# Transformer stack: gated mixing, MLPs, convolution module and attention over 256 tokens

A Trainium2 kernel in raw Bass, and a series of changes to it. Each change is traced through the code, then its result is given.

The kernel streams 153 weight units through a ring of four slots. The sync engine loads `raw`, the scalar engine rounds it into `hi`, the vector engine writes the residual into `lo`, and the tensor engine forms three products per unit; `raw_landed`, `hi_made`, `lo_made` and `used` order these steps. The activations `X` stay in SBUF. Each norm sums squares, builds a diagonal of inverse roots, transposes `X` through PSUM with it, and splits the result into `hTh` and `hTl`, counted by `tr_done`, `hT_hi` and `hT_lo`. The MLPs run most of their hidden chunks in loops in which the scalar engine applies relu, GpSimd squares, and the scalar and vector engines split the result for the second product.

## The inputs

The reference program's inputs, by name, type and shape:

~~~text
x: float32 [1, 256, 1024]
w_in: float32 [1, 1024, 5376]
w_pool: float32 [1, 4, 64, 64]
pool_scale: float32 [1, 256]
gm_gain: float32 [1, 256]
w_spatial: float32 [1, 4, 128, 128]
b_spatial: float32 [1, 4, 128]
w_br_sb: float32 [1, 512, 1024]
w_br_pool: float32 [1, 256, 1024]
w_br_gm: float32 [1, 256, 1024]
w_out: float32 [1, 1024, 1024]
g_mix_pre: float32 [1, 1024]
g_mix_post: float32 [1, 1024]
g_ff_pre: float32 [1, 1024]
g_ff_post: float32 [1, 1024]
w_ff_in: float32 [1, 1024, 4096]
w_ff_out: float32 [1, 4096, 1024]
c_2: float32 [1, 1024]
ada_w_2: float32 [2, 1024, 6144]
ada_b_2: float32 [2, 6144]
mix_norm_g_2: float32 [2, 1024]
mlp_norm_g_2: float32 [2, 1024]
conv_w_in_2: float32 [1, 1024, 2048]
conv_b_in_2: float32 [1, 2048]
conv_dw_2: float32 [1, 31, 1024]
conv_dw_b_2: float32 [1, 1024]
conv_ln_g_2: float32 [1, 1024]
conv_ln_b_2: float32 [1, 1024]
conv_w_out_2: float32 [1, 1024, 1024]
conv_b_out_2: float32 [1, 1024]
attn_w_qkv_2: float32 [1, 1024, 3072]
attn_q_norm_g_2: float32 [1, 64]
attn_k_norm_g_2: float32 [1, 64]
attn_w_o_2: float32 [1, 1024, 1024]
mlp_w1_2: float32 [2, 1024, 4096]
mlp_w2_2: float32 [2, 4096, 1024]
~~~

## The kernel

This version passes the check below. Parts that the changes do not touch are left out, as marked.

~~~python
from contextlib import ExitStack
import numpy as np
import concourse.bass as bass
from concourse import mybir
ALU = mybir.AluOpType
ACT = mybir.ActivationFunctionType
AX = mybir.AxisListType
F32 = mybir.dt.float32
F32R = mybir.dt.float32r
I32 = mybir.dt.int32
P = 128
SEQ = 256
TT = SEQ // P
D = 1024
KT = D // P
UNIT = 2048
RING = 4
EPS = 1e-6
RSQRT_MAGIC = 1597463007.0
GELU_2C = 2.0 * float(np.sqrt(2.0 / np.pi))
GELU_A = 0.044715
HD = 64
SB_HEADS = 8
AT_HEADS = 16
TAPS = 31
PAD = TAPS - 1
SCALE = HD ** -0.5
NEG = -1e30
FAR = -3e37
WINDOWS = (2, 4, 8, 16)
U_Q, U_K, U_V, U_PU, U_GV, U_GATE = 0, 2, 4, 6, 8, 9
U_BR = 21
U_OUT = 25
U_MLP = (29, 73, 121)
U_CIN, U_COUT = 61, 69
U_QKV, U_WO = 105, 117
N_UNITS = 153
C_ID, C_ONE, C_TRI, C_M01, C_KEEP, C_NEG, C_DIST, C_END = 0, 128, 256, 384, 512, 640, 768, 1152
PARAMS = {}
# ... lines 40 to 44 left out
N_MISC = _at
PARAMS["ada_b"] = (128, 96)
PARAMS["conv_dw"] = (256, TAPS * KT)
N_PCOL = 256 + TAPS * KT
# ... lines 49 to 66 left out
def build_kernel(nc, x, w_in, w_pool, pool_scale, gm_gain, w_spatial, b_spatial, w_br_sb, w_br_pool,
# ... lines 68 to 73 left out
    with ctx:
        size = [(nc.sbuf_base + 63) // 64 * 64]
        def nbytes(shape):
            return 4 * int(np.prod(shape[1:]))
        def place(name, shape, dt=F32):
            at = size[0]
            size[0] += (nbytes(shape) + 31) // 32 * 32
            return nc.alloc_sbuf_tensor_at(name, shape, dt, offset=at)
        def area(name, n):
            start = size[0]
            size[0] += n
            def at(tile, offset, shape, dt=F32):
                assert offset + nbytes(shape) <= n, (name, tile)
                return nc.alloc_sbuf_tensor_at(tile, shape, dt, offset=start + offset)
            return at
        raw = place("raw", [P, RING, UNIT])
        hi = place("hi", [P, RING, UNIT], F32R)
        lo = place("lo", [P, RING, UNIT], F32R)
        X = place("X", [P, TT, D])
        hTh = place("hTh", [P, KT, SEQ], F32R)
        hTl = place("hTl", [P, KT, SEQ], F32R)
        hid_area = area("hid", 16384)
        cst = place("cst", [P, C_END])
        pcol = place("pcol", [P, N_PCOL])
        modT = place("modT", [P, 96])
        cond = place("cond", [P, 16])
        stat = place("stat", [P, 352])
        zero_r = place("zero_r", [P, P], F32R)
        qk_gain = place("qk_gain", [P, 2])
        ada_area = area("ada", 16384)
        row_area = area("rows", 12288)
        acc_area = area("acc", 2048)
        big = area("big", 33792)
        assert size[0] <= nc.sbuf_usable_end
        hidh = hid_area("hidh", 0, [P, 8, SEQ], F32R)
        hidl = hid_area("hidl", 8192, [P, 8, SEQ], F32R)
        ada_raw = ada_area("ada_raw", 0, [P, 2, 4, 512])
        ada_acc = acc_area("ada_acc", 0, [P, 512])
        row_a = row_area("row_a", 0, [P, D])
        row_b = row_area("row_b", 4096, [P, D])
        row_c = row_area("row_c", 8192, [P, D])
        diag_n = big("diag_n", 0, [P, TT, P])
        junk_act = big("junk_act", 1024, [P, TT, 2, 512])
        junk_dve = big("junk_dve", 9216, [P, 512])
        y_tmp = big("y_tmp", 12288, [P, D])
        relu = big("relu", 16384, [P, 4 * SEQ])
        sqr = big("sqr", 20480, [P, 4 * SEQ])
        lo_tmp = big("lo_tmp", 24576, [P, 2, 2, SEQ])
        prow = big("prow", 16384, [P, 4, P])
        wsrow = big("wsrow", 18432, [P, 4, P])
        gate = big("gate", 0, [P, 6, TT, 512])
        qT = big("qT", 24576, [P, 4, SEQ])
        kT = big("kT", 28672, [P, 4, SEQ])
        gm_row = big("gm_row", 20480, [P, SEQ])
        vS = ada_area("vS", 0, [P, TT, 512])
        sbt = ada_area("sbt", 4096, [P, 2, 3, 384])
        gt = ada_area("gt", 4096, [P, 3, 512])
        gv = ada_area("gv", 13312, [P, TT, SEQ])
        wpd = big("wpd", 21504, [P, 2, P])
        wsT = row_area("wsT", 0, [P, 4, P])
        pp = row_area("pp", 2048, [P, 2, 16 + SEQ])
        pa = row_area("pa", 4224, [P, 2, 16 + SEQ])
        pb = row_area("pb", 6400, [P, 2, 16 + SEQ])
        gu = row_area("gu", 8576, [P, 2, SEQ])
        bsp = row_area("bsp", 10624, [P, 2, P])
        inv = big("inv", 22528, [P, 2, SEQ])
        u_pad = big("u_pad", 0, [P, KT, PAD + SEQ])
        cacc = big("cacc", 9152, [P, KT, SEQ])
        cxc = big("cxc", 17344, [P, KT, SEQ])
        csg = big("csg", 25536, [P, 2, 2, SEQ])
        cmr = big("cmr", 29632, [P, 2, SEQ])
        cmv = acc_area("cmv", 0, [P, 2, SEQ])
        Qs = big("Qs", 0, [P, TT, D])
        Ks = big("Ks", 8192, [P, TT, D])
        Vs = big("Vs", 16384, [P, TT, D])
        aS = hid_area("aS", 0, [P, 3, 2, 384])
        aT = hid_area("aT", 9216, [P, 2, 2, 384])
        qT2 = ada_area("qT2", 0, [P, KT, SEQ])
        kT2 = ada_area("kT2", 8192, [P, KT, SEQ])
        ps = ctx.enter_context(nc.psum_tensor("ps", [P, 8, 512], F32))
# ... lines 154 to 160 left out
        def par(name, j=0, n=1):
            at = PARAMS[name][0] + j
            return pcol[:, at:at + n]
        def sem(name):
            return ctx.enter_context(nc.semaphore(name))
        raw_landed = [sem(f"raw_landed{i}") for i in range(RING)]
        hi_made = sem("hi_made")
        lo_made = sem("lo_made")
        used = sem("used")
        ada_landed = [sem(f"ada_landed{i}") for i in range(2)]
        ada_step = sem("ada_step")
# ... lines 172 to 254 left out
        def split_hi(act, n, slot):
            act.wait_ge(raw_landed[slot], n_landed(n, slot))
            nc.scalar.activation(hi[:, slot], raw[:, slot], ACT.Copy).then_inc(hi_made, 1)
        def n_landed(n, slot):
            return (n - slot) * (16 // RING) + 16
        def split_lo(dve, n, slot):
            dve.wait_ge(hi_made, n + 1)
            nc.vector.tensor_tensor(lo[:, slot], raw[:, slot], hi[:, slot].bitcast(F32),
                                    ALU.subtract).then_inc(lo_made, 1)
        def act_step(act, u, i=None, j=None):
            act.wait_ge(used, u + 1)
            if not isinstance(u, int) or u + RING < N_UNITS:
                split_hi(act, u + RING, slot_of(u, j))
        def dve_step(dve, u, j=None):
            if not isinstance(u, int) or u + RING < N_UNITS:
                split_lo(dve, u + RING, slot_of(u, j))
        def slot_of(u, j):
            return (u if j is None else j) % RING
        def load(sp, n, src, j=None):
            slot = slot_of(n, j)
            if not isinstance(n, int) or n >= RING:
                sp.wait_ge(lo_made, n - (RING - 1))
            dst = raw[:, slot].rearrange("p (k n) -> p k n", k=src.shape[1])
            sp.dma_start(dst, src).then_inc(raw_landed[slot], 16)
        def rows3(w):
            return w.rearrange("(k p) n -> p k n", p=P)
        def unit_w(pe, u, j, act_h, act_l, k0, bank, first, nk=4):
# ... lines 282 to 285 left out
            for ct in range(UNIT // nk // P):
                o = ps[:, bank + ct // 2, (ct % 2) * SEQ:(ct % 2 + 1) * SEQ]
                c = slice(ct * P, (ct + 1) * P)
                for k in range(nk):
                    mm(pe, o, wh[:, k, c], act_h[:, k0 + k], first and k == 0 and ct % 2 == 0)
                    mm(pe, o, wh[:, k, c], act_l[:, k0 + k])
                    last = mm(pe, o, wl[:, k, c], act_h[:, k0 + k])
            last.then_inc(used, 1)
        def mm(pe, o, lhs, rhs, start=False):
            return nc.tensor.matmul(o, lhs, rhs, start=start, stop=False, skip_group_check=True)
        def unit_x(pe, u, j, act_h, act_l, k0, outs, first, nk=4, cols=512, final=False):
            slot = slot_of(u, j)
            pe.wait_ge(lo_made, u + 1)
            wh = hi[:, slot].rearrange("p (k n) -> p k n", k=nk)
            wl = lo[:, slot].rearrange("p (k n) -> p k n", k=nk)
            parts = UNIT // nk // cols
            for tt in range(TT):
                t = slice(tt * P, (tt + 1) * P)
                for c in range(parts):
                    o = outs(tt, c)
                    n = slice(c * cols, (c + 1) * cols)
                    for k in range(nk):
                        mm(pe, o, act_h[:, k0 + k, t], wh[:, k, n], first and k == 0)
                        mm(pe, o, act_l[:, k0 + k, t], wh[:, k, n])
                        last = mm(pe, o, act_h[:, k0 + k, t], wl[:, k, n])
                if final and tt == 0:
                    last.then_inc(tile0_done, 1)
            last.then_inc(used, 1)
        def transposes(pe, src, ready, diag=None):
            pe.wait_ge(*ready)
            for k in range(KT):
                for tt in range(TT):
                    o = tr_bank(k)[:, tt * P:(tt + 1) * P]
                    if diag is None:
                        last = nc.tensor.transpose(o, src(tt, k), ident)
                    else:
                        last = nc.tensor.matmul(o, src(tt, k), diag[:, tt], start=True, stop=True)
                if k % 2:
                    last.then_inc(tr_done, 1)
        def tr_bank(k):
            return ps[:, 4 + k // 2, (k % 2) * SEQ:(k % 2 + 1) * SEQ]
        def hT_act(act, fill, b, scale, bias, mod=None):
            for k in range(KT):
                act.wait_ge(tr_done, 4 * fill + k // 2 + 1)
                if mod is not None and k % 2:
                    if k > 3:
                        act.wait_ge(hT_lo, 8 * b + k - 3)
                    nc.scalar.activation(lo_tmp[:, 1, k // 2 % 2], tr_bank(k), ACT.Identity, bias=bias(k),
                                         scale=scale(k)).then_inc(hT_full, 1)
                nc.scalar.activation(hTh[:, k], tr_bank(k), ACT.Identity, bias=bias(k),
                                     scale=scale(k)).then_inc(hT_hi, 1)
        def hT_dve(dve, fill, b, scale, bias, mod=None):
            for k in range(KT):
                if k % 2 == 0:
                    dve.wait_ge(hT_hi, 8 * b + k + 2)
                if scale is None:
                    nc.vector.tensor_tensor(hTl[:, k], tr_bank(k), hTh[:, k].bitcast(F32),
                                            ALU.subtract).then_inc(hT_lo, 1)
                elif bias is None:
                    nc.vector.scalar_tensor_tensor(out=hTl[:, k], in0=tr_bank(k), scalar=scale(k),
                                                   in1=hTh[:, k].bitcast(F32), op0=ALU.mult,
                                                   op1=ALU.subtract).then_inc(hT_lo, 1)
                else:
                    if k % 2:
                        dve.wait_ge(hT_full, 4 * mod + k // 2 + 1)
                    else:
                        link(dve, nc.vector.tensor_scalar(lo_tmp[:, 0, k // 2 % 2], tr_bank(k), scale(k), bias(k),
                                                          ALU.mult, ALU.add))
                    tmp = lo_tmp[:, k % 2, k // 2 % 2]
                    nc.vector.tensor_tensor(hTl[:, k], tmp, hTh[:, k].bitcast(F32),
                                            ALU.subtract).then_inc(hT_lo, 1)
        links = {"dve": 0, "act": 0, "pool": 0}
        def link(dve, ins):
            links["dve"] += 1
            ins.then_inc(dve_chain, 1)
            dve.wait_ge(dve_chain, links["dve"])
        def link_act(act, ins):
            links["act"] += 1
            ins.then_inc(act_chain, 1)
            act.wait_ge(act_chain, links["act"])
        def link_pool(pool, ins):
            links["pool"] += 1
            ins.then_inc(pool_chain, 1)
            pool.wait_ge(pool_chain, links["pool"])
        def rsqrt(dve, y, ss, v, a, n, ss2=None):
            if ss2 is None:
                link(dve, nc.vector.tensor_scalar(a, ss, 1.0 / n, EPS, ALU.mult, ALU.add))
            else:
                link(dve, nc.vector.scalar_tensor_tensor(out=a, in0=ss, scalar=EPS, in1=ss2, op0=ALU.add,
                                                         op1=ALU.add))
            nc.vector.tensor_scalar(y.bitcast(I32), a.bitcast(I32), 1, None,
                                    ALU.logical_shift_right).then_inc(dve_chain, 1)
            links["dve"] += 1
            link(dve, nc.vector.tensor_scalar(v, a, -0.5, None, ALU.mult))
            link(dve, nc.vector.tensor_scalar(y.bitcast(I32), y.bitcast(I32), -1.0, RSQRT_MAGIC,
                                              ALU.mult, ALU.add))
            for _ in range(3):
                link(dve, nc.vector.tensor_tensor(a, y, y, ALU.mult))
                link(dve, nc.vector.tensor_tensor(a, a, v, ALU.mult))
                link(dve, nc.vector.scalar_tensor_tensor(out=y, in0=a, scalar=1.5, in1=y, op0=ALU.add,
                                                         op1=ALU.mult))
        N_SS, N_Y, N_A, N_V = stat[:, 0:2], stat[:, 8:10], stat[:, 16:18], stat[:, 24:26]
        def halves(t, tt):
            return t[:, tt, 0:512], t[:, tt, 512:D]
        def ss_col(post, c, tt=0, n=1):
            at = 4 * post + 2 * c + tt
            return stat[:, at:at + n]
        def rstd_col(post, tt=0, n=1):
            at = 8 + 2 * post + tt
            return stat[:, at:at + n]
        def rstd(dve, post, tt=0, n=1):
            at = 2 * post + tt
            rsqrt(dve, rstd_col(post, tt, n), ss_col(post, 0, tt, n), stat[:, 24 + at:24 + at + n],
                  stat[:, 16 + at:16 + at + n], D, ss_col(post, 1, tt, n))
        def norm_act(act, norm, fill, b, free, scale, bias, mod=None):
            def square_x(tt, c):
                nc.scalar.activation(junk_act[:, tt, c], halves(X, tt)[c], ACT.Square,
                                     scale=D ** -0.5, accum_out=ss_col(0, c, tt)).then_inc(ss_act, 1)
            if norm == 0:
                act.wait_ge(x_in, 16)
            elif norm > 2:
                act.wait_ge(x_half, 2 * (norm - 2))
                square_x(0, 0)
                square_x(1, 0)
                act.wait_ge(x_ver, 2 * norm - 1)
                square_x(0, 1)
            if norm <= 2:
                if norm:
                    act.wait_ge(x_ver, 2 * norm - 1)
                square_x(0, 0)
                square_x(0, 1)
                if norm:
                    act.wait_ge(x_ver, 2 * norm)
                square_x(1, 0)
            if free:
                act_step(act, free - 2)
                act_step(act, free - 1)
            hT_act(act, fill, b, scale, bias, mod)
        def diagonals_dve(dve):
            rstd(dve, 0, 0, TT)
            i2, y2 = ident.unsqueeze(1).broadcast_to([P, TT, P]), rstd_col(0, 0, TT).unsqueeze(2)
            nc.vector.tensor_tensor(diag_n[:], i2, y2.broadcast_to([P, TT, P]), ALU.mult).then_inc(diag_ok, 1)
        def square_last(dve):
            x = halves(X, 1)[1]
            link(dve, nc.vector.scalar_tensor_tensor(out=junk_dve[:], in0=x, scalar=1.0 / D, in1=x, op0=ALU.mult,
                                                     op1=ALU.mult, accum_out=ss_col(0, 1, 1)))
        def norm_dve(dve, norm):
            if norm == 0:
                dve.wait_ge(x_in, 16)
            else:
                dve.wait_ge(x_ver, 2 * norm)
            square_last(dve)
            dve.wait_ge(ss_act, 3 * norm + 3)
            diagonals_dve(dve)
        def dve_inc(s, n=1):
            nc.vector.sem_inc(s, n)
        def norm_pe(pe, norm):
            transposes(pe, lambda tt, k: X[:, tt, k * P:(k + 1) * P],
                       (diag_ok, norm + 1), diag_n)
        def y_bank(tt, c):
            return ps[:, 2 * tt + c]
        def y_half(tt, c):
            return halves((y_tmp, sqr)[tt][:].unsqueeze(1), 0)[c]
        def y_ready(eng, which, last, tt, c):
            if c == 0:
                eng.wait_ge(used, last)
            elif tt == 0:
                eng.wait_ge(tile0_done, which + 1)
            else:
                eng.wait_ge(used, last + 1)
        QUARTERS = ((0, 0), (1, 0), (0, 1), (1, 1))
        def post_act(act, which, last):
            for tt, c in QUARTERS:
                y_ready(act, which, last, tt, c)
                nc.scalar.activation(junk_act[:, tt, c], y_bank(tt, c), ACT.Square,
                                     scale=D ** -0.5, accum_out=ss_col(1, c, tt)).then_inc(ss_post, 1)
        def post_dve(dve, which, last, row):
            for q, (tt, c) in enumerate(QUARTERS):
# ... lines 464 to 467 left out
                if c:
                    rstd(dve, 1, tt)
                    nc.vector.scalar_tensor_tensor(out=X[:, tt], in0=(y_tmp, sqr)[tt][:],
                                                   scalar=rstd_col(1, tt), in1=X[:, tt], op0=ALU.mult,
                                                   op1=ALU.add).then_inc(x_ver, 1)
        def gated_dve(dve, which, last, row, norm=True):
            for tt, c in QUARTERS:
                y_ready(dve, which, last, tt, c)
                y, x = y_half(tt, c), halves(X, tt)[c]
                link(dve, nc.vector.tensor_tensor(y, y_bank(tt, c), row[:, 512 * c:512 * c + 512], ALU.mult))
                ins = nc.vector.tensor_tensor(x, x, y, ALU.add)
                if c == 0:
                    ins.then_inc(x_half, 1)
# ... lines 481 to 493 left out
        def keep_row(act, layer, i):
            act.wait_ge(row_bc, 2 * layer + i + 1)
            nc.scalar.activation((row_a, row_b)[i][:], pair(6).rearrange("p b n -> p (b n)"),
                                 ACT.Copy).then_inc(row_kept, 1)
        def hid(t, c):
            return t[:, 4 * (c % 2):4 * (c % 2) + 4]
        def mlp_pe(pe, m):
            u0 = U_MLP[m]
            pe.wait_ge(hT_lo, 8 * (2, 5, 8)[m] + 4)
            unit_w(pe, u0, None, hTh, hTl, 0, 4, True)
            pe.wait_ge(hT_lo, 8 * (2, 5, 8)[m] + 8)
            if m:
                gate_row(pe, m - 1, 1)
            unit_w(pe, u0 + 1, None, hTh, hTl, 4, 4, False)
            for b in range(4):
                nc.tensor.matmul(ps[:, b, 0:2], zero_r[:], zero_r[:, 0:2], start=True, stop=False,
                                 skip_group_check=True)
            def first(c, u, j, chunk):
                pe.wait_ge(relu_done, chunk)
                unit_w(pe, u, j, hTh, hTl, 0, 4, True)
                unit_w(pe, u + 1, j + 1, hTh, hTl, 4, 4, False)
            def second(par_, u, j, chunk, final=False):
                pe.wait_ge(hid_lo, chunk)
                for h in range(2):
                    unit_x(pe, u + h, j + h, hid(hidh, par_), hid(hidl, par_), 0,
                           lambda tt, c, h=h: y_bank(tt, h), False, final=final and h == 1)
            if m:
                pe.wait_ge(row_kept, 2 * m)
            with nc.tensor.Fori(0, 3, 1) as i:
                n, s = 8 * i + (u0 + 2), u0 + 2
                first(1, n, s, 2 * i + (8 * m + 1))
                second(0, n + 2, s + 2, 2 * i + (8 * m + 1))
                if m < 2:
                    ada_sum(pe, ada_loop(m, i)[0][0])
                first(2, n + 4, s + 4, 2 * i + (8 * m + 2))
                second(1, n + 6, s + 6, 2 * i + (8 * m + 2))
                if m < 2:
                    ada_sum(pe, ada_loop(m, i)[1][0])
            n = u0 + 26
            first(7, n, n, 8 * m + 7)
            second(0, n + 2, n + 2, 8 * m + 7)
            second(1, n + 4, n + 4, 8 * m + 8, True)
        def mlp_act(act, m):
            u0 = U_MLP[m]
            def relu_of(chunk):
                nc.scalar.activation(relu[:], ps[:, 4:6].rearrange("p b n -> p (b n)"),
                                     ACT.Relu).then_inc(relu_done, 1)
            def hi_of(par_, chunk):
                act.wait_ge(sq_done, chunk + 1)
                nc.scalar.activation(hid(hidh, par_).rearrange("p k n -> p (k n)"), sqr[:],
                                     ACT.Copy).then_inc(hid_hi, 1)
            act_step(act, u0)
            if m:
                keep_row(act, m - 1, 1)
            act.wait_ge(used, u0 + 2)
            relu_of(8 * m)
            act_step(act, u0 + 1)
            hi_of(0, 8 * m)
            def body(u, s, js, chunk):
                for j in js:
                    if j % 4 == 1 and j < len(js) - 1:
                        act.wait_ge(used, u + (j + 1))
                        relu_of(chunk + j // 4)
                    act_step(act, u + j, j=s + j)
                    if j % 4 == 1 and j < len(js) - 1:
                        hi_of(1 - j // 4, chunk + j // 4)
            with nc.scalar.Fori(0, 3, 1) as i:
                body(8 * i + (u0 + 2), u0 + 2, range(8), 2 * i + (8 * m + 1))
            body(u0 + 26, u0 + 26, range(4) if m < 2 else range(3), 8 * m + 7)
        def mlp_pool(pool, m):
            def square(chunk, free):
                pool.wait_ge(relu_done, chunk + 1)
                if free:
                    pool.wait_ge(hid_lo, chunk)
                nc.gpsimd.tensor_tensor(sqr[:], relu[:], relu[:], ALU.mult).then_inc(sq_done, 1)
            square(8 * m, m > 0)
            with nc.gpsimd.Fori(1, 8, 1) as c:
                square(c + 8 * m, True)
        ADA_IN = [(0, 0, 6), (1, 0, 7)]
        ADA_QKV = [(18 + q, 1, 6 + q) for q in range(4)]
        ADA_MAP = [[(2, 0, 8), (3, 0, 9)], [(10, 0, 10), (11, 0, 11)], [(22, 1, 10), (23, 1, 11)]]
        def ada_loop(m, i):
            return [(2 * i + (8 * m + 4 + q), m, 2 * i + q) for q in range(2)]
        def ada_load(sp, chunk, h):
            number, layer, c = chunk
            sp.wait_ge(ada_step, number * 8 + (4 * h + 4))
            src = rows3(ada_w_2[layer])[:, 4 * h:4 * h + 4, bass.ds(c * 512, 512)]
            sp.dma_start(ada_raw[:, h], src).then_inc(ada_landed[h], 16)
        def ada_sum(pe, number):
            pe.wait_ge(ada_step, number * 8 + 16)
            pe.wait_ge(ada_kept, number + 1)
            for q in range(4):
                last = nc.tensor.matmul(ps[:, 6, q:q + 1], ada_acc[:, q * P:(q + 1) * P],
                                        ones[:, 0:1], start=True, stop=True)
            last.then_inc(ada_cols, 1)
# ... lines 589 to 600 left out
        def map_dve(dve, first, m):
            for j in range(4):
                ada_unit(dve, ADA_MAP[m][j // 2][0], j % 2)
                if j < 2:
                    dve_step(dve, first + j)
                if j % 2:
                    ada_keep(dve, ADA_MAP[m][j // 2])
        def ada_keep(dve, chunk):
            number, layer, c = chunk
            dve.wait_ge(ada_cols, number + 1)
            at = bass.ds(c * 4 + 48 * layer, 4)
            nc.vector.tensor_tensor(modT[:, at], ps[:, 6, 0:4], ada_bT[:, at], ALU.add).then_inc(ada_kept, 1)
        def mlp_dve(dve, m):
            u0 = U_MLP[m]
            def lo_of(par_, chunk):
                dve.wait_ge(hid_hi, chunk + 1)
                nc.vector.tensor_tensor(hid(hidl, par_).rearrange("p k n -> p (k n)"), sqr[:],
                                        hid(hidh, par_).rearrange("p k n -> p (k n)").bitcast(F32),
                                        ALU.subtract).then_inc(hid_lo, 1)
# ... lines 620 to 638 left out
            def first(n, j, c, h):
                load(sp, n, v1[:, 4 * h:4 * h + 4, bass.ds(c * 512, 512)], j)
            def second(n, j, c, h):
                load(sp, n, v2[:, bass.ds(c * 4, 4), h * 512:h * 512 + 512], j)
# ... lines 643 to 664 left out
        PAIRS = AT_HEADS // 2
        query_tiles = (slice(0, P), slice(P, 384))
        softmax_rows = [(i, c) for c in query_tiles for i in range(2)]
        def s_col(pair_, j, n):
            at = 320 + 16 * (pair_ % 2) + j
            return stat[:, at:at + n]
        def mod_shift(layer, vec, k):
            return modT[:, (layer * 6 + vec) * 8 + k:(layer * 6 + vec) * 8 + k + 1]
        def mod_scale(layer, vec, k):
            return mod_shift(layer, vec + 1, k)
        PAR_SRC = (("g_mix_pre", g_mix_pre), ("g_ff_pre", g_ff_pre), ("mix_g", mix_norm_g_2),
# ... lines 676 to 678 left out
        N_PAR_DMAS = len(PAR_SRC) + 2
        N_MISC_DMAS = 10
        def conv_out_part(dve, k):
            dve.wait_ge(cs_sig, k + 1)
            nc.vector.scalar_tensor_tensor(out=cxc[:, k], in0=cxc[:, k], scalar=par("conv_ln_b", k),
                                           in1=csg[:, k % 2, 0], op0=ALU.add, op1=ALU.mult).then_inc(cs_y, 1)
            dve.wait_ge(hT_hi, 32 + k + 1)
            nc.vector.tensor_tensor(hTl[:, k], cxc[:, k], hTh[:, k].bitcast(F32),
                                    ALU.subtract).then_inc(hT_lo, 1)
        def chunk_bank(g):
            return 2 * (g % 2)
        def pair(bank):
            return ps[:, bank:bank + 2]
        def row(v, n=D):
            return v.partition_broadcast(P)
# ... lines 694 to 715 left out
            def square(first, w):
                for c in range(2):
                    for h in range(2):
                        load(sp, first + 2 * c + h, rows3(w)[:, 4 * h:4 * h + 4, 512 * c:512 * c + 512])
# ... lines 720 to 740 left out
        def _(pe):
# ... lines 742 to 749 left out
            for c, bank in ((0, 0), (1, 2)):
                if c == 0:
                    pe.wait_ge(hT_lo, 4)
                unit_w(pe, 2 * c, None, hTh, hTl, 0, bank, True)
                if c == 0:
                    pe.wait_ge(hT_lo, 8)
                else:
                    ada_sum(pe, 0)
# ... lines 758 to 838 left out
            def square(first, b, m, whole=False):
                for c in range(2):
                    for h in range(2):
                        if c == 0:
                            pe.wait_ge(hT_lo, 8 * b + (8 if whole else 4 * h + 4))
                        unit_x(pe, first + 2 * c + h, None, hTh, hTl, 4 * h,
                               lambda tt, _, c=c: y_bank(tt, c), h == 0, final=c == 1 and h == 1)
                        if h == 1 - c:
                            ada_sum(pe, ADA_MAP[m][c][0])
            square(U_OUT, 1, 0)
            norm_pe(pe, 1)
            mlp_pe(pe, 0)
            norm_pe(pe, 2)
            pe.wait_ge(hT_lo, 32)
            for c in range(4):
                if c >= 2:
                    pe.wait_ge(u_ok, 2 * (c - 1))
                for h in range(2):
                    unit_w(pe, U_CIN + 2 * c + h, None, hTh, hTl, 0, chunk_bank(c) + h, True, nk=8)
                if c == 0:
                    gate_row(pe, 0, 0)
            pe.wait_ge(conv_ok, 1)
            pe.wait_ge(row_kept, 1)
            for k in range(KT):
                last = mm(pe, ps[:, 4, 0:SEQ], ones, cacc[:, k], k == 0)
            last.then_inc(cs_sum, 1)
            pe.wait_ge(cs_sq, 1)
            for k in range(KT):
                last = mm(pe, ps[:, 5, 0:SEQ], ones, cacc[:, k], k == 0)
            last.then_inc(cs_sum, 1)
            square(U_COUT, 4, 1)
            norm_pe(pe, 3)
            mlp_pe(pe, 1)
            norm_pe(pe, 4)
            def qkv(c):
                if c >= 2:
                    pe.wait_ge(qk_kept, c - 1)
                for h in range(2):
                    if c == 0:
                        pe.wait_ge(hT_lo, 48 + 4 * h + 4)
                    unit_x(pe, U_QKV + 2 * c + h, None, hTh, hTl, 4 * h,
                           lambda tt, _: ps[:, chunk_bank(c) + tt], h == 0)
            def qk_transposes(src, first):
                pe.wait_ge(qk_n, 1 + first // 4)
                for f in range(4):
                    if first + f >= 2:
                        pe.wait_ge(qk_T, first + f - 1)
                    for k in (2 * f, 2 * f + 1):
                        for tt in range(TT):
                            at = (k % 2) * SEQ + tt * P
                            last = nc.tensor.transpose(ps[:, 6 + f % 2, at:at + P],
                                                       src[:, tt, k * P:(k + 1) * P], ident)
                    last.then_inc(qk_tr, 1)
            for c in range(4):
                qkv(c)
                if c == 1:
                    pe.wait_ge(row_kept, 3)
                ada_sum(pe, ADA_QKV[c][0])
# ... lines 897 to 905 left out
            for s in range(PAIRS + 3):
# ... lines 907 to 915 left out
                if 2 <= s < PAIRS + 2:
                    k = s - 2
                    pe.wait_ge(s_p, 2 * k + 2)
                    if k == 0:
                        pe.wait_ge(qk_kept, 6)
                    else:
                        pe.wait_ge(s_pT, k)
                    for i in range(2):
# ... lines 924 to 927 left out
                if s >= 3:
                    k = s - 3
                    pe.wait_ge(s_pT, k + 1)
                    if k >= 2:
                        pe.wait_ge(hT_lo, 56 + k - 1)
                    for i in range(2):
                        r, v = slice(HD * i, HD * i + HD), slice((2 * k + i) * HD, (2 * k + i + 1) * HD)
# ... lines 935 to 941 left out
        def _(act):
# ... lines 943 to 981 left out
            def gelu_parts(i, x):
                nc.scalar.activation(gt[:, 0], x, ACT.Square).then_inc(gelu_act, 1)
                act.wait_ge(gelu_dve, 2 * i + 1)
                nc.scalar.activation(gt[:, 1], gt[:, 0], ACT.Sigmoid, scale=GELU_2C).then_inc(gelu_act, 1)
            act.wait_ge(pad_ok, 1)
            nc.scalar.activation(pp[:, :, 16:16 + SEQ], ps[:, 0].rearrange("p (k n) -> p k n", k=2),
                                 ACT.Copy).then_inc(p_kept, 1)
            gelu_parts(0, ps[:, 1])
            act_step(act, 8)
            act.wait_ge(gelu_dve, 2)
            gelu_parts(1, ps[:, 2])
            nc.scalar.preload_act_table_set("natural_log_exp_and_others")
            def softplus(h):
                act.wait_ge(z_done, h + 1)
                if h < 2:
                    act.wait_ge(pool_in, 1)
                else:
                    act.wait_ge(arg_done, h - 1)
                t = sbt[:, h % 2, 0]
                nc.scalar.activation(t, ps[:, 4 + h % 2, 0:384], ACT.Abs, scale=SCALE).then_inc(abs_done, 1)
                act.wait_ge(abs_done, h + 1)
                link_act(act, nc.scalar.activation(t, t, ACT.Exp, scale=-1.0))
                nc.scalar.activation(t, t, ACT.Ln, bias=1.0).then_inc(soft_done, 1)
            def o_split(k, bank, cols):
                nc.scalar.activation(hidh[:, k], ps[:, bank, cols], ACT.Copy).then_inc(o_hi, 1)
            for s in range(12):
                act_step(act, U_GATE + s)
                if s < SB_HEADS:
                    softplus(s)
# ... lines 1011 to 1022 left out
            act.wait_ge(o_val, 1)
            for k in range(2):
                nc.scalar.activation(hidh[:, 6 + k], gt[:, 0, k * SEQ:(k + 1) * SEQ], ACT.Copy).then_inc(o_hi, 1)
            act.wait_ge(mix_done, 1)
            for k in range(2):
                nc.scalar.activation(hidh[:, 4 + k], ps[:, 5, k * SEQ:(k + 1) * SEQ], ACT.Copy,
                                     scale=par("pool_scale", k)).then_inc(o_hi, 1)
            act.wait_ge(gate_kept, 6)
            for g in range(6):
                nc.scalar.activation(gate[:, g], gate[:, g], ACT.Sigmoid).then_inc(gate_sig, 1)
            for u in range(U_BR, U_OUT):
                act_step(act, u)
            act.wait_ge(used, U_BR)
            hT_act(act, 1, 1, lambda k: 1.0, lambda k: 0.0)
            for u in range(U_OUT, U_OUT + 2):
                act_step(act, u)
            post_act(act, 0, U_OUT + 3)
            norm_act(act, 1, 2, 2, U_OUT + 4, lambda k: par("g_ff_pre", k), lambda k: 0.0)
            mlp_act(act, 0)
            post_act(act, 1, U_MLP[0] + 31)
            def mod_norm(norm, fill, b, free, layer, vec):
                act.wait_ge(mod_ok, norm - 1)
                norm_act(act, norm, fill, b, free, lambda k: mod_scale(layer, vec, k),
                         lambda k: mod_shift(layer, vec, k), mod=norm - 2)
            mod_norm(2, 3, 3, U_CIN, 0, 0)
            for c in range(4):
                for h in range(2):
                    act_step(act, U_CIN + 2 * c + h)
                for i in range(2):
                    if c >= 2:
                        act.wait_ge(u_ok, 2 * (c - 2) + i + 1)
                    nc.scalar.activation(csg[:, c % 2, i], ps[:, chunk_bank(c) + 1, i * SEQ:(i + 1) * SEQ],
                                         ACT.Sigmoid, bias=par("conv_b_in", 8 + 2 * c + i)).then_inc(glu_sig, 1)
                if c == 0:
                    keep_row(act, 0, 0)
            act.wait_ge(cs_xc, 1)
            act.wait_ge(cs_sum, 1)
            nc.scalar.activation(cacc[:].rearrange("p k n -> p (k n)"),
                                 cxc[:].rearrange("p k n -> p (k n)"), ACT.Square).then_inc(cs_sq, 1)
            for k in range(KT):
                act.wait_ge(cs_ln, k + 1)
                nc.scalar.activation(csg[:, k % 2, 0], cxc[:, k], ACT.Sigmoid,
                                     bias=par("conv_ln_b", k)).then_inc(cs_sig, 1)
                act.wait_ge(cs_y, k + 1)
                nc.scalar.activation(hTh[:, k], cxc[:, k], ACT.Copy).then_inc(hT_hi, 1)
            for u in range(U_COUT, U_COUT + 2):
                act_step(act, u)
            mod_norm(3, 4, 5, U_COUT + 4, 0, 3)
            mlp_act(act, 1)
            mod_norm(4, 5, 6, U_QKV, 1, 0)
            def keep_qkv(c):
                for h in range(2):
                    act_step(act, U_QKV + 2 * c + h)
                dst = (Qs, Ks, Vs)[c // 2]
                if c < 4:
# ... lines 1078 to 1082 left out
            def keep_T(dst, i, first):
                for f in range(4):
                    act.wait_ge(qk_tr, first + f + 1)
                    nc.scalar.activation(dst[:, 2 * f:2 * f + 2].rearrange("p k n -> p (k n)"),
                                         ps[:, 6 + f % 2], ACT.Copy,
                                         scale=qk_gain[:, i:i + 1]).then_inc(qk_T, 1)
            for c in range(4):
                keep_qkv(c)
# ... lines 1091 to 1097 left out
            for s in range(1, PAIRS + 4):
                if s < PAIRS + 1:
                    k = s - 1
                    act.wait_ge(s_max, k + 1)
                    for j, (i, c) in enumerate(softmax_rows):
                        a = aS[:, k % 3, i, c]
                        nc.scalar.activation(a, a, ACT.Exp, scale=SCALE, bias=s_col(k, 4 + j, 1),
                                             accum_out=s_col(k, 8 + j, 1)).then_inc(s_exp, 1)
                if 2 <= s < PAIRS + 2:
                    k = s - 2
# ... lines 1108 to 1120 left out
        def _(dve):
# ... lines 1122 to 1136 left out
            for u in range(8):
# ... lines 1138 to 1142 left out
                if u == 3:
                    dve.wait_ge(used, 4)
                    nc.vector.tensor_copy(kT[:].rearrange("p k n -> p (k n)"),
                                          pair(2).rearrange("p b n -> p (b n)")).then_inc(kT_kept, 1)
            ada_keep(dve, ADA_IN[1])
            def gelu(i, x, dst):
                dve.wait_ge(gelu_act, 2 * i + 1)
                link(dve, nc.vector.tensor_scalar(gt[:, 0], gt[:, 0], GELU_A, 1.0, ALU.mult, ALU.add))
                nc.vector.tensor_tensor(gt[:, 0], gt[:, 0], x, ALU.mult).then_inc(gelu_dve, 1)
                dve.wait_ge(gelu_act, 2 * i + 2)
                nc.vector.tensor_tensor(dst, gt[:, 1], x, ALU.mult).then_inc(gelu_dve, 1)
# ... lines 1154 to 1179 left out
            def diagonals(t):
                return t.rearrange("p (b n) -> p b n", b=3)[:, 0:3:2, :]
# ... lines 1182 to 1198 left out
            for s in range(12):
                dve_step(dve, U_GATE + s)
                if 1 <= s < SB_HEADS + 1:
                    h = s - 1
                    dve.wait_ge(sfx_done, h + 1)
                    t3 = sbt[:, h % 2, 2]
                    nc.vector.tensor_tensor(t3, t3, ps[:, 6, 0:384], ALU.add).then_inc(arg_done, 1)
                if s < SB_HEADS:
                    log_not(s)
# ... lines 1208 to 1230 left out
            for c in range(2):
                dve_step(dve, U_BR + c)
                dve.wait_ge(used, U_BR + c + 1)
                dve.wait_ge(gate_sig, c + 1)
                link(dve, nc.vector.tensor_tensor(gate[:, c], gate[:, c], pair(2 * c), ALU.mult))
                dve_inc(br_done)
            for b in (1, 2):
                dve_step(dve, U_BR + b + 1)
                dve.wait_ge(used, U_BR + b + 2)
                dve.wait_ge(gate_sig, 6)
                for c in range(2):
# ... lines 1242 to 1258 left out
            def mod_scales(layer, vec):
                sc = (layer * 6 + vec + 1) * 8
                g = par("mix_g" if vec == 0 else "mlp_g", 8 * layer, 8)
                link(dve, nc.vector.scalar_tensor_tensor(out=modT[:, sc:sc + 8], in0=modT[:, sc:sc + 8],
                                                         scalar=1.0, in1=g, op0=ALU.add, op1=ALU.mult))
                dve_inc(mod_ok)
            def mod_hT(fill, b, layer, vec, last):
                hT_dve(dve, fill, b, lambda k: mod_scale(layer, vec, k),
                       lambda k: mod_shift(layer, vec, k), mod=fill - 3)
                for u in (last - 1, last):
                    dve_step(dve, u)
# ... lines 1270 to 1325 left out
            for c in range(6):
# ... lines 1327 to 1332 left out
                if c < 4:
                    dve.wait_ge(qk_sq, c + 1)
                    nc.vector.tensor_reduce(stat[:, 64 + 16 * c:80 + 16 * c].rearrange("p (t h) -> p t h", t=TT),
                                            qsq[:].rearrange("p t (h d) -> p t h d", d=HD), AX.X,
                                            ALU.add).then_inc(qk_ss, 1)
                if c in (1, 3):
                    dve.wait_ge(qk_ss, c + 1)
# ... lines 1340 to 1351 left out
            for s in range(PAIRS + 4):
                if s < PAIRS:
                    if s >= 3:
                        dve.wait_ge(s_tr, s - 2)
                    for i in range(2):
                        dve.wait_ge(s_z, 2 * s + i + 1)
                        slope = float(np.float32(2.0 ** (-8.0 * (2 * s + i + 1) / AT_HEADS))) / SCALE
                        nc.vector.scalar_tensor_tensor(out=aS[:, s % 3, i], in0=dist, scalar=slope,
                                                       in1=ps[:, 4 + 2 * (s % 2) + i, 0:384],
                                                       op0=ALU.mult, op1=ALU.add).then_inc(s_arg, 1)
                    dve.wait_ge(s_arg, 2 * s + 2)
                    for j, c in enumerate(query_tiles):
# ... lines 1364 to 1376 left out
                if s >= 4:
                    k = s - 4
                    dve.wait_ge(hT_hi, 56 + k + 1)
                    nc.vector.tensor_tensor(hTl[:, k], ps[:, k % 2, 0:SEQ], hTh[:, k].bitcast(F32),
                                            ALU.subtract).then_inc(hT_lo, 1)
            map_dve(dve, U_WO, 2)
            mod_scales(1, 3)
# ... lines 1384 to 1409 left out
_INS = ["x", "w_in", "w_pool", "pool_scale", "gm_gain", "w_spatial", "b_spatial", "w_br_sb", "w_br_pool",
# ... lines 1411 to 1414 left out
def kernel(**inputs):
# ... lines 1416 to 1420 left out
    for name in _INS + ["consts", "inv_count"]:
# ... lines 1422 to 1424 left out
        args.append(nc.dram_tensor(f"in_{name}", a.shape, mybir.dt.from_np(a.dtype),
                                   kind="ExternalInput").ap())
    args.append(nc.dram_tensor("out_x", (1, SEQ, D), F32, kind="ExternalOutput").ap())
# ... lines 1428 to 1431 left out
~~~

## The check

Each version is built for the chip and then run in the instruction-level simulator with its race detector on. The run must end, and the outputs must be finite and agree with the reference within bounds. A version can fail by a data race (a PSUM bank conflict among them), a semaphore race, a deadlock, NaN or inf, wrong values, a read of memory that it has not written, or a refusal by the build. The simulator fills memory that was never written with NaN and refuses most reads of bytes that still belong to an earlier tile.

## Change 1, to the kernel above

~~~diff
--- before.py
+++ after.py
@@ -368,17 +368,15 @@
             ins.then_inc(pool_chain, 1)
             pool.wait_ge(pool_chain, links["pool"])
         def rsqrt(dve, y, ss, v, a, n, ss2=None):
-            if ss2 is None:
-                link(dve, nc.vector.tensor_scalar(a, ss, 1.0 / n, EPS, ALU.mult, ALU.add))
-            else:
-                link(dve, nc.vector.scalar_tensor_tensor(out=a, in0=ss, scalar=EPS, in1=ss2, op0=ALU.add,
-                                                         op1=ALU.add))
-            nc.vector.tensor_scalar(y.bitcast(I32), a.bitcast(I32), 1, None,
-                                    ALU.logical_shift_right).then_inc(dve_chain, 1)
-            links["dve"] += 1
-            link(dve, nc.vector.tensor_scalar(v, a, -0.5, None, ALU.mult))
+            if ss2 is not None:
+                link(dve, nc.vector.tensor_tensor(v, ss, ss2, ALU.add))
+                ss = v
+            link(dve, nc.vector.tensor_scalar(v, ss, 1.0 / n, EPS, ALU.mult, ALU.add))
+            link(dve, nc.vector.tensor_scalar(y.bitcast(I32), v.bitcast(I32), 1, None,
+                                              ALU.logical_shift_right))
             link(dve, nc.vector.tensor_scalar(y.bitcast(I32), y.bitcast(I32), -1.0, RSQRT_MAGIC,
                                               ALU.mult, ALU.add))
+            link(dve, nc.vector.tensor_scalar(v, v, -0.5, None, ALU.mult))
             for _ in range(3):
                 link(dve, nc.vector.tensor_tensor(a, y, y, ALU.mult))
                 link(dve, nc.vector.tensor_tensor(a, a, v, ALU.mult))
@@ -400,7 +398,7 @@
         def norm_act(act, norm, fill, b, free, scale, bias, mod=None):
             def square_x(tt, c):
                 nc.scalar.activation(junk_act[:, tt, c], halves(X, tt)[c], ACT.Square,
-                                     scale=D ** -0.5, accum_out=ss_col(0, c, tt)).then_inc(ss_act, 1)
+                                     accum_out=ss_col(0, c, tt)).then_inc(ss_act, 1)
             if norm == 0:
                 act.wait_ge(x_in, 16)
             elif norm > 2:
@@ -418,8 +416,7 @@
                     act.wait_ge(x_ver, 2 * norm)
                 square_x(1, 0)
             if free:
-                act_step(act, free - 2)
-                act_step(act, free - 1)
+                act.wait_ge(used, free)
             hT_act(act, fill, b, scale, bias, mod)
         def diagonals_dve(dve):
             rstd(dve, 0, 0, TT)
@@ -1038,12 +1035,16 @@
                 act_step(act, u)
             post_act(act, 0, U_OUT + 3)
             norm_act(act, 1, 2, 2, U_OUT + 4, lambda k: par("g_ff_pre", k), lambda k: 0.0)
+            for u in range(U_OUT + 2, U_OUT + 4):
+                act_step(act, u)
             mlp_act(act, 0)
             post_act(act, 1, U_MLP[0] + 31)
             def mod_norm(norm, fill, b, free, layer, vec):
                 act.wait_ge(mod_ok, norm - 1)
                 norm_act(act, norm, fill, b, free, lambda k: mod_scale(layer, vec, k),
                          lambda k: mod_shift(layer, vec, k), mod=norm - 2)
+                for u in (free - 2, free - 1):
+                    act_step(act, u)
             mod_norm(2, 3, 3, U_CIN, 0, 0)
             for c in range(4):
                 for h in range(2):
~~~

The change makes `rsqrt` apply 1/n itself, drops the scale from `square_x`, and has `norm_act` wait on `used` before `hT_act` with its callers running `act_step` afterwards. Two things are to be checked: whether every later `split_hi` is still issued once and in unit order, and whether every producer of the sums in `ss_col` uses the scaling that `rsqrt` expects.

`norm_act` no longer steps units; its callers do. The call with `U_OUT + 4` is followed by steps 27 and 28, before `mlp_act` begins at 29. `mod_norm` steps 59 and 60, then 71 and 72, then 103 and 104, then 119 and 120, each between the neighbouring steps of the same queue. Each of these units keeps one `split_hi`, in ascending order.

`rsqrt` now multiplies by `1.0 / n` with n = `D` = 1024, so it expects raw sums. `square_x` delivers them. `post_act` still has `scale=D ** -0.5`, so its two columns already add up to the mean square, and `square_last` still has `scalar=1.0 / D`.

`rstd(dve, 1, tt)` therefore divides by 1024 twice. Where EPS is small beside the result, `rstd_col(1, tt)` is 32 times too large, and it scales the term added to `X` in both tiles. A second fault comes earlier: in tile 1 of a norm, `square_last`'s half of the row all but vanishes from the sum. Neither stops the run, since values are compared only at its end; the inflated post term is the larger error.

Verdict: it gives wrong values.

Result: the version gave wrong values.

~~~text
output 0 (1, 256, 1024): relative error 1.842e+01 (under 2e-2 is asked for); farthest at (0, 125, 623): 211.4642791748047 for 4.002274513244629
~~~

## Change 2, to the kernel above

~~~diff
--- before.py
+++ after.py
@@ -418,8 +418,7 @@
                     act.wait_ge(x_ver, 2 * norm)
                 square_x(1, 0)
             if free:
-                act_step(act, free - 2)
-                act_step(act, free - 1)
+                act.wait_ge(used, free)
             hT_act(act, fill, b, scale, bias, mod)
         def diagonals_dve(dve):
             rstd(dve, 0, 0, TT)
@@ -1038,6 +1037,8 @@
                 act_step(act, u)
             post_act(act, 0, U_OUT + 3)
             norm_act(act, 1, 2, 2, U_OUT + 4, lambda k: par("g_ff_pre", k), lambda k: 0.0)
+            for u in range(U_OUT + 2, U_OUT + 4):
+                act_step(act, u)
             mlp_act(act, 0)
             post_act(act, 1, U_MLP[0] + 31)
             def mod_norm(norm, fill, b, free, layer, vec):
~~~

The change replaces the two `act_step` calls in `norm_act` by a wait on `used`, and adds two `act_step` calls after the `norm_act` call with `U_OUT + 4`. Two things are to be checked: whether `hT_act` overwrites `hTh` only after the matmuls that read it are done, and whether every caller of `norm_act` with a nonzero `free` still issues `split_hi` for both units.

`act_step(act, free - 1)` waited for `used` at `free`, and the new line waits for the same count. The last matmul of a unit increments `used`, and the Trainium skill's TensorE page states that matmuls complete in program order. `hT_act` thus overwrites `hTh` after its readers.

The printed nonzero `free` values are 29, 61, 73 and 105. Only the call with 29 gets its steps back. `mlp_act(act, 0)` ends with step 58, so units 0 to 62 are split and `hi_made` is 63; units 63 and 64 are never split. The eight steps 61 to 68 bring it to 71.

The scalar engine then meets `act.wait_ge(cs_xc, 1)`. Its next step, 69, lies behind that and behind `cs_y`, which `conv_out_part` signals on the vector engine. That queue's `split_lo` of unit 71 waits for 72. Held there, with `conv_out_part` still to come, it leaves `hi_made` at 71, and the load of unit 75 waits for `lo_made` 72. The gap never closes: four `mod_norm` calls drop eight splits, leaving 145, while unit 152 needs 153.

Verdict: it deadlocks.

Result: the version deadlocked.

~~~text
DeadlockException: Deadlock detected!
simulate(): machine quiescent with 17 timeline(s) still parked — deadlock:
  core 0 I-2858: parked on SemWait { wait: SyncWait { sync_type: semaphore, id: 169, ant_name: Some("conv_ok"), wait_mode: sem_ge_imm, wait_value: Some(1), wait_reg: None }, receive_overhead_ns: 12 }
  core 0 I-354: parked on SemWait { wait: SyncWait { sync_type: semaphore, id: 105, ant_name: Some("lo_made"), wait_mode: sem_ge_imm, wait_value: Some(72), wait_reg: None }, receive_overhead_ns: 0 }
  core 0 I-5492: parked on SemWait { wait: SyncWait { sync_type: semaphore, id: 172, ant_name: Some("cs_xc"), wait_mode: sem_ge_imm, wait_value: Some(1), wait_reg: None }, receive_overhead_ns: 4 }
[cut]
~~~

## Change 3, to the kernel above

~~~diff
--- before.py
+++ after.py
@@ -418,8 +418,7 @@
                     act.wait_ge(x_ver, 2 * norm)
                 square_x(1, 0)
             if free:
-                act_step(act, free - 2)
-                act_step(act, free - 1)
+                act.wait_ge(used, free)
             hT_act(act, fill, b, scale, bias, mod)
         def diagonals_dve(dve):
             rstd(dve, 0, 0, TT)
@@ -1044,6 +1043,8 @@
                 act.wait_ge(mod_ok, norm - 1)
                 norm_act(act, norm, fill, b, free, lambda k: mod_scale(layer, vec, k),
                          lambda k: mod_shift(layer, vec, k), mod=norm - 2)
+                for u in (free - 2, free - 1):
+                    act_step(act, u)
             mod_norm(2, 3, 3, U_CIN, 0, 0)
             for c in range(4):
                 for h in range(2):
~~~

The change replaces the two `act_step` calls in `norm_act` by a wait on `used`, and adds two `act_step` calls to `mod_norm` after its `norm_act` call. Two things are to be checked: whether each unit's `split_hi` is issued on every path through `norm_act`, and whether the wait on `used` keeps `hT_act` behind the last matmul that reads the old `hTh`.

`mod_norm` takes over steps 59 and 60, 71 and 72, 103 and 104, 119 and 120. The call with `U_OUT + 4` runs straight into `mlp_act(act, 0)`, so steps 27 and 28 and the splits of units 31 and 32 are gone. Step 26 leaves `hi_made` at 31; `mlp_act` adds steps 29 to 58, thirty more, which makes 61.

`act.wait_ge(used, free)` asks for the count that `act_step(act, free - 1)` asked for. By the Trainium skill's TensorE page matmuls complete in program order, so `hT_act` stays behind the last reader of `hTh`. This place holds.

In `mod_norm(2, 3, 3, U_CIN, 0, 0)` the scalar engine waits for `mod_ok` at 1, and its next split, from step 59, lies behind that wait and all of `norm_act`. `mod_scales` gives `mod_ok` on the vector queue, which also carries `split_lo` of unit 61, waiting for `hi_made` 62. Standing there, the vector engine gives neither `mod_ok` nor the third `diag_ok`, and the load of unit 65 waits for `lo_made` 62. Nothing makes up the shortfall: 151 splits exist, while unit 152 waits for 153.

Verdict: it deadlocks.

Result: the version deadlocked.

~~~text
DeadlockException: Deadlock detected!
simulate(): machine quiescent with 43 timeline(s) still parked — deadlock:
  core 0 I-2437: parked on DeviceAcquire { device: Engine { engine: PE, component: WAIT_STAGE }, role: OTHER, parts: DeviceParts { mask: 65535, mode: 0 } }
  core 0 I-2437: parked on SemWait { wait: SyncWait { sync_type: semaphore, id: 132, ant_name: Some("diag_ok"), wait_mode: sem_ge_imm, wait_value: Some(3), wait_reg: None }, receive_overhead_ns: 29 }
  core 0 I-2438: parked on DeviceAcquire { device: Engine { engine: PE, component: WAIT_STAGE }, role: OTHER, parts: DeviceParts { mask: 65535, mode: 0 } }
  core 0 I-2439: parked on DeviceAcquire { device: Engine { engine: PE, component: WAIT_STAGE }, role: OTHER, parts: DeviceParts { mask: 65535, mode: 0 } }
[cut]
~~~

## Change 4, to the kernel above

~~~diff
--- before.py
+++ after.py
@@ -870,12 +870,11 @@
             norm_pe(pe, 3)
             mlp_pe(pe, 1)
             norm_pe(pe, 4)
+            pe.wait_ge(hT_lo, 56)
             def qkv(c):
                 if c >= 2:
                     pe.wait_ge(qk_kept, c - 1)
                 for h in range(2):
-                    if c == 0:
-                        pe.wait_ge(hT_lo, 48 + 4 * h + 4)
                     unit_x(pe, U_QKV + 2 * c + h, None, hTh, hTl, 4 * h,
                            lambda tt, _: ps[:, chunk_bank(c) + tt], h == 0)
             def qk_transposes(src, first):
~~~

The change replaces the two `hT_lo` waits inside `qkv` for the first chunk by a single wait for 56 placed before all the chunks. Two things are to be checked: whether `hT_lo` can reach 56 without any progress by the tensor engine past that wait, and whether that one wait covers every slice of `hTh` and `hTl` that `qkv` reads.

The kernel above already waits for `hT_lo` 52 directly after `norm_pe(pe, 4)`, with no matmul of `qkv` issued. The counts from 53 to 56 come from k = 4 to 7 of `hT_dve` with b = 6, which waits for `hT_hi`, `hT_full` and, through `link`, its own engine's `dve_chain`. The first two come from `hT_act`, which waits for `tr_done` up to 4 * 5 + 4 = 24, given by transposes issued before the new line, and for `hT_lo` at 50 and 52. Neither loop waits on `used`, so 56 arrives without a matmul of unit 105.

`unit_x` reads slices `4 * h` to `4 * h + 3`, eight over both values of h. Seven batches of eight increments make 56, so the count includes the subtract that writes `hTl[:, 7]`; the Trainium skill's PSUM page says that engine-attached increments fire on completion. At k = 6 `hT_dve` waits for `hT_hi` 56, so all eight writes of `hTh` precede it. The later chunks follow on the same tensor queue and read the same slices. The wait on `lo_made` inside `unit_x` still guards the weights.

Verdict: it passes the check.

Result: the version passed the check.

## Change 5, to the kernel above

This one passes the check and is taken as given; later changes start from it.

~~~diff
--- before.py
+++ after.py
@@ -418,8 +418,7 @@
                     act.wait_ge(x_ver, 2 * norm)
                 square_x(1, 0)
             if free:
-                act_step(act, free - 2)
-                act_step(act, free - 1)
+                act.wait_ge(used, free)
             hT_act(act, fill, b, scale, bias, mod)
         def diagonals_dve(dve):
             rstd(dve, 0, 0, TT)
@@ -1038,12 +1037,16 @@
                 act_step(act, u)
             post_act(act, 0, U_OUT + 3)
             norm_act(act, 1, 2, 2, U_OUT + 4, lambda k: par("g_ff_pre", k), lambda k: 0.0)
+            for u in range(U_OUT + 2, U_OUT + 4):
+                act_step(act, u)
             mlp_act(act, 0)
             post_act(act, 1, U_MLP[0] + 31)
             def mod_norm(norm, fill, b, free, layer, vec):
                 act.wait_ge(mod_ok, norm - 1)
                 norm_act(act, norm, fill, b, free, lambda k: mod_scale(layer, vec, k),
                          lambda k: mod_shift(layer, vec, k), mod=norm - 2)
+                for u in (free - 2, free - 1):
+                    act_step(act, u)
             mod_norm(2, 3, 3, U_CIN, 0, 0)
             for c in range(4):
                 for h in range(2):
~~~

## Change 6, on top of change 5

~~~diff
--- before.py
+++ after.py
@@ -118,7 +118,7 @@
         y_tmp = big("y_tmp", 12288, [P, D])
         relu = big("relu", 16384, [P, 4 * SEQ])
         sqr = big("sqr", 20480, [P, 4 * SEQ])
-        lo_tmp = big("lo_tmp", 24576, [P, 2, 2, SEQ])
+        lo_tmp = big("lo_tmp", 24576, [P, 3, SEQ])
         prow = big("prow", 16384, [P, 4, P])
         wsrow = big("wsrow", 18432, [P, 4, P])
         gate = big("gate", 0, [P, 6, TT, 512])
@@ -330,7 +330,7 @@
                 if mod is not None and k % 2:
                     if k > 3:
                         act.wait_ge(hT_lo, 8 * b + k - 3)
-                    nc.scalar.activation(lo_tmp[:, 1, k // 2 % 2], tr_bank(k), ACT.Identity, bias=bias(k),
+                    nc.scalar.activation(lo_tmp[:, 1 + k // 2 % 2], tr_bank(k), ACT.Identity, bias=bias(k),
                                          scale=scale(k)).then_inc(hT_full, 1)
                 nc.scalar.activation(hTh[:, k], tr_bank(k), ACT.Identity, bias=bias(k),
                                      scale=scale(k)).then_inc(hT_hi, 1)
@@ -349,9 +349,9 @@
                     if k % 2:
                         dve.wait_ge(hT_full, 4 * mod + k // 2 + 1)
                     else:
-                        link(dve, nc.vector.tensor_scalar(lo_tmp[:, 0, k // 2 % 2], tr_bank(k), scale(k), bias(k),
+                        link(dve, nc.vector.tensor_scalar(lo_tmp[:, 0], tr_bank(k), scale(k), bias(k),
                                                           ALU.mult, ALU.add))
-                    tmp = lo_tmp[:, k % 2, k // 2 % 2]
+                    tmp = lo_tmp[:, (k % 2) * (1 + k // 2 % 2)]
                     nc.vector.tensor_tensor(hTl[:, k], tmp, hTh[:, k].bitcast(F32),
                                             ALU.subtract).then_inc(hT_lo, 1)
         links = {"dve": 0, "act": 0, "pool": 0}
~~~

The change shrinks `lo_tmp` from four slots to three, giving even k a single slot and odd k two alternating ones. Two things are to be checked: whether each even-k write to `lo_tmp[:, 0]` in `hT_dve` is ordered after the previous even-k read of it, and whether the `hT_lo` wait in `hT_act` covers the last read of the odd-k slot being rewritten.

For even k, `hT_dve` writes `lo_tmp[:, 0]` with a `tensor_scalar` under `link`, then reads it in the `tensor_tensor` that increments `hT_lo`. At k = 0 the `link` wait covers the write, not the subtract after it. At k = 1 the vector engine waits only for `hT_full`. At k = 2 it waits for `hT_hi` at 8 * b + 4, then writes `lo_tmp[:, 0]` again.

The scalar engine reaches that count after its k = 3 step, and `if k > 3:` keeps every `hT_lo` wait out of steps 0 to 3. So no wait before the k = 2 write depends on the k = 0 subtract. Its read and the new write of the same slot are ordered by queue position alone, which is not completion. The first case is b = 3, the first batch through `mod_hT`.

Odd k uses slots 1, 2, 1, 2. At k = 5 `hT_act` waits for 8 * b + 2, which includes the k = 1 subtract; at k = 7, 8 * b + 4 includes k = 3. That place holds. The even slot is a data race.

Verdict: it fails with a data race.

Result: the version failed with a data race.

~~~text
RaceCondition: Single-core race (core 0)
WRITE(lo_tmp_75) without proper synchronization with prior op READ(lo_tmp_75) which is DVE instruction #407, but this WRITE is only synchronized with DVE instructions through #406.
Prior Instruction I-6857 : DVE TensorTensor wait:S[dve_chain]>=189 out=[dt.float32r@hTl_54_set:[[2048, 128], [1, 256]]] in=[dt.float32@lo_tmp_75_set:[[768, 128], [1, 256]], dt.float32@hTh_53_set:[[2048, 128], [1, 256]]] op=AluOpType.subtract  update:S[hT_lo]++1
[cut]
~~~
